# A change to a kernel

A Trainium2 kernel in raw Bass for eight cores. Each change is traced through the code before it is run; then its result is given, and at the end why.

## The inputs

From the reference program:

~~~python
D_MODEL = 2048
BATCH = 8
SEQ = 2048
DEPTH = 1
N_META = 16
POOL_WIDTH = D_MODEL // 2
POOL_WINDOWS = (2, 4, 8, 16)
N_POOL_GROUPS = len(POOL_WINDOWS)
POOL_GROUP_DIM = POOL_WIDTH // N_POOL_GROUPS
CONV_WIDTH = D_MODEL // 2
CONV_KERNEL = 31
D_FF = 4 * D_MODEL
IN_COLS = POOL_WIDTH + 2 * CONV_WIDTH + 2 * D_MODEL
RMS_EPS = 1e-6
LN_EPS = 1e-5
def setup_inputs(seed: int = 0) -> dict:
    key = jax.random.key(seed)
    ks = jax.random.split(key, 24)
    f32 = jnp.float32
    n = lambda k, shape, s: jax.random.normal(k, shape, f32) * s
    gain = lambda k, shape: 1.0 + 0.05 * jax.random.normal(k, shape, f32)
    return {
        "x": jax.random.normal(ks[0], (BATCH, SEQ, D_MODEL), f32),
        "meta": n(ks[1], (N_META, D_MODEL), 1.0),
        "g_pre_mix": gain(ks[2], (DEPTH, D_MODEL)),
        "w_in": n(ks[3], (DEPTH, D_MODEL, IN_COLS), D_MODEL ** -0.5),
        "w_pool_grp": n(ks[4], (DEPTH, N_POOL_GROUPS, POOL_GROUP_DIM, POOL_GROUP_DIM), POOL_GROUP_DIM ** -0.5),
        "pool_scale": gain(ks[5], (DEPTH, POOL_WIDTH)),
        "w_pool_out": n(ks[6], (DEPTH, POOL_WIDTH, D_MODEL), POOL_WIDTH ** -0.5),
        "w_dw": n(ks[7], (DEPTH, CONV_KERNEL, CONV_WIDTH), CONV_KERNEL ** -0.5),
        "b_dw": n(ks[8], (DEPTH, CONV_WIDTH), 0.02),
        "conv_ln_g": gain(ks[9], (DEPTH, CONV_WIDTH)),
        "conv_ln_b": n(ks[10], (DEPTH, CONV_WIDTH), 0.02),
        "w_conv_out": n(ks[11], (DEPTH, CONV_WIDTH, D_MODEL), CONV_WIDTH ** -0.5),
        "w_o": n(ks[12], (DEPTH, D_MODEL, D_MODEL), D_MODEL ** -0.5),
        "g_post_mix": gain(ks[13], (DEPTH, D_MODEL)),
        "g_pre_mlp": gain(ks[14], (DEPTH, D_MODEL)),
        "w_up": n(ks[15], (DEPTH, D_MODEL, D_FF), D_MODEL ** -0.5),
        "w_down": n(ks[16], (DEPTH, D_FF, D_MODEL), D_FF ** -0.5),
        "g_post_mlp": gain(ks[17], (DEPTH, D_MODEL)),
    }
~~~

## The kernel

This version passes the check below. Parts that the changes do not touch are left out, as marked.

~~~python
import contextlib
import numpy as np
import concourse.bass as bass
import concourse.mybir as mybir
from concourse.bass_utils import run_bass_kernel_spmd
F32 = mybir.dt.float32
BF16 = mybir.dt.bfloat16
AF = mybir.ActivationFunctionType
ALU = mybir.AluOpType
AX = mybir.AxisListType
D = 2048
SEQ = 2048
NMETA = 16
CW = 1024
KCONV = 31
TP = 1024
NPASS = SEQ // TP
RMS_EPS = 1e-6
# ... lines 19 to 30 left out
    def up(self, sem, *step):
        n = self.now.get(sem, 0) + 1
        self.now[sem] = n
        assert self.value.setdefault((sem,) + step, n) == n, (sem, step)
        return 1
    def at(self, sem, *step):
        if self.strict:
            return self.value[(sem,) + step]
        return self.value.get((sem,) + step, 1)
class Dry:
    def then_inc(self, sem, n):
        return self
    def wait_ge(self, sem, n):
        return self
# ... lines 45 to 48 left out
def build_program():
    nc = bass.Bass("TRN2", target_bir_lowering=False, dynamic_dma_scratch_size=DMA_SCRATCH)
    def din(name, shape):
        return nc.dram_tensor(name, list(shape), F32, kind="ExternalInput").ap()
    x_d = din("x", [16, 128, SEQ])
# ... lines 54 to 63 left out
    h_d = nc.dram_tensor("h_keep", [16, 128, SEQ], F32, kind="Internal").ap()
# ... lines 65 to 72 left out
        at = ptr[0]
# ... lines 74 to 76 left out
    wdw = cst[:, 0:248]
    gpm, gpl, gqm, gql = (cst[:, 248 + 16 * i:264 + 16 * i] for i in range(4))
    psc, bdw, lng, lnb = (cst[:, 312 + 8 * i:320 + 8 * i] for i in range(4))
# ... lines 80 to 83 left out
    wgrp = sb(room(4096), [128, 4, 2, 256], BF16, "wgrp")
# ... lines 85 to 93 left out
    U = sb(U0, [128, 2, 16, 512], BF16, "u")
    F = sb(F0, [128, 2, 16, 512], F32, "f")
# ... lines 96 to 98 left out
    hid = sb(H0, [128, 16, TP], BF16, "hid")
    cc = sb(H0, [128, 8, TP], F32, "cc")
    pB = [[sb(H0 + 4096 * j + 2048 * h, [128, 512], BF16, f"pB{j}_{h}") for j in range(8)] for h in range(2)]
    hsq = sb(H0, [128, 8, 512], F32, "hsq")
    vst = sb(H0 + 16384, [128, 2, TP], F32, "vst")
    sgst = sb(H0 + 24576, [128, 2, TP], F32, "sgst")
    aa = sb(A0, [128, 8, 1056], BF16, "aa")
    pA = sb(P0, [128, 8, TP], BF16, "pA")
    def piece(i, name):
        return sb(S0 + 2048 * i, [128, 512], F32, name)
# ... lines 109 to 120 left out
    i_r = [r_o, piece(7, "ri1")]
    xsq0 = [accY, accH]
    metaT = sb(S0 + 2048, [128, 16, 16], F32, "metaT")
    msq = sb(S0 + 3072, [128, 16, 16], F32, "msq")
# ... lines 125 to 127 left out
    mss = sb(S0 + 1536, [128, 16], F32, "mss")
    mrt = sb(S0 + 1600, [128, 16], F32, "mrt")
# ... lines 130 to 140 stand in the diff
    users = [[] for _ in range(8)]
    def add_tile(name, src, slot):
        i = len(tiles)
        tile_no[name] = i
        tiles.append(src)
# ... lines 146 to 150 left out
    for s in range(NPASS):
        ahead = [((kind, s, t), w_in_d[IN_AT[kind] + t]) for kind, t in FRONT]
# ... lines 153 to 157 left out
        for i, (name, src) in enumerate(ahead):
# ... lines 159 to 163 left out
        for i, (name, src) in enumerate(back):
# ... lines 165 to 169 left out
    def cols(s, h):
        return slice(s * TP + h * 512, s * TP + h * 512 + 512)
# ... lines 172 to 175 left out
    LAST = NPASS - 1
    T = Counts()
    BK = {}
    with contextlib.ExitStack() as es:
        def semaphore(name):
            return es.enter_context(nc.semaphore("s_" + name))
        mm_done, act_done, dve_done = semaphore("mm_done"), semaphore("act_done"), semaphore("dve_done")
        tile_in = [semaphore(f"tile{i}") for i in range(8)]
        x0_in = [semaphore(f"x0_{i}") for i in range(8)]
        x1_in = [semaphore(f"x1_{i}") for i in range(4)]
# ... lines 186 to 191 stand in the diff
        cst_in, meta_in, wgrp_in = (semaphore(n) for n in ("cst_in", "meta_in", "wgrp_in"))
# ... lines 193 to 203 stand in the diff
            def take(i, step, by):
                if freed[i] is not None:
# ... lines 206 to 210 left out
            def next_bank(step, by):
                i = ring[0] % 6
                ring[0] += 1
                return take(i, step, by)
            def arrive(name):
                i = tile_no[name]
                e.wait_ge(tile_in[slot_of[i]], 16 * slot_use[i])
                return slots[slot_of[i]]
            def leave(name):
                T.value[("mm", "tile", tile_no[name])] = T.now["mm"]
            def group(step, by, w, n, c0, nk, rhs, pace=None, cols_n=512):
                bk = next_bank(step, by)
                for k in range(nk):
                    if pace is not None:
                        pace(k)
                    inst = e.matmul(bk[:, 0:cols_n], lhsT=w[:, k * n + c0:k * n + c0 + 128], rhs=rhs(k), start=(k == 0),
                                    stop=(k == nk - 1))
                inst.then_inc(mm_done, T.up("mm", *step))
            def raw_tile(kind, h, w):
# ... lines 230 to 237 stand in the diff
                        if k == 15:
                            inst.then_inc(mm_done, T.up("mm", *steps[oc]))
            def meta_group(kind, j, w, c0, i):
                step = ("m" + kind, j)
                bk = take(6 + i, step, "act")
                for k in range(16):
                    inst = e.matmul(bk[:, 0:16], lhsT=w[:, k * 256 + c0:k * 256 + c0 + 128], rhs=uTm[:, k, :],
                                    start=(k == 0), stop=(k == 15))
                inst.then_inc(mm_done, T.up("mm", *step))
# ... lines 247 to 256 left out
            def in_tile(kind, s, t, w, halves):
                for h in halves:
                    for oc in range(2):
                        group((kind, s, 2 * t + oc, h), "act", w, 256, oc * 128, 16, lambda k: U[:, h, k, :], u_pace(s, h))
            def in_tile_pairs(kind, s, t, w):
                for oc in range(2):
                    for h in range(2):
                        group((kind, s, 2 * t + oc, h), "act", w, 256, oc * 128, 16, lambda k: U[:, h, k, :], u_pace(s, h))
# ... lines 265 to 268 left out
            for s in range(NPASS):
                if s == 0:
# ... lines 271 to 280 left out
                    for (kind, t), w in zip(RAW, held):
                        raw_tile(kind, 1, w)
                        if kind == "g":
                            e.wait_ge(dve_done, T.at("dve", "a0", 1, 15))
                            ones_sum(("N1", 0, 1), accH, "act")
                    e.wait_ge(dve_done, T.at("dve", "uTm"))
                    for (kind, t), w in zip(RAW, held):
# ... lines 288 to 300 stand in the diff
                    leave((kind, s, t))
                    if s > 0 and (kind, t) == ("v", 0):
                        e.wait_ge(dve_done, T.at("dve", "af", s - 1, 1, 15))
# ... lines 304 to 323 stand in the diff
                        e.wait_ge(act_done, T.at("act", "grp", s, 7, 1))
                    for j in (2 * pr, 2 * pr + 1):
                        group(("ya", s, h, j), "dve", w, 512, (j % 4) * 128, 8, lambda k: pA[:, k, h * 512:(h + 1) * 512])
                    if pr % 2 == 1:
                        leave(("po", s, h, pr // 2))
# ... lines 329 to 402 left out
                for g, (h, c0, n) in enumerate(groups(s)):
                    for t in range(8):
# ... lines 405 to 412 left out
                        if t == 0 and g > 0:
                            h0, d0, n0 = groups(s)[g - 1]
# ... lines 415 to 417 left out
            h, c0, n = groups(LAST)[last]
            e.wait_ge(dve_done, T.at("dve", "af", LAST, last, 15))
            ones_sum(("NF", LAST, last), (accY, accH)[h][:, c0:c0 + n], "act", 6, n)
        def scalar(e):
            def root(step, dst, n=512, bias=eps[:, 0:1]):
# ... lines 423 to 448 stand in the diff
                bk = bank_of(kind, s, j, h)
                half = slice(h * 512, (h + 1) * 512)
                if kind == "v":
                    if j >= 2:
                        e.wait_ge(dve_done, T.at("dve", "glu", s, j - 2))
                    e.activation(out=vst[:, j % 2, half], in_=bk, func=AF.Copy).then_inc(
                        act_done, T.up("act", "v", s, j, h))
                elif kind == "g":
                    if j >= 2:
                        e.wait_ge(dve_done, T.at("dve", "glu", s, j - 2))
                    e.activation(out=sgst[:, j % 2, half], in_=bk, func=AF.Sigmoid).then_inc(
                        act_done, T.up("act", "g", s, j, h))
                elif kind == "z":
                    if j >= 4:
                        e.wait_ge(dve_done, T.at("dve", "zkeep", s, j - 4))
                    elif s == 0:
                        e.wait_ge(dve_done, T.at("dve", "u", 0, 0, 15))
                    else:
                        e.wait_ge(out_kept[0], 64 * s)
# ... lines 468 to 477 stand in the diff
                e.wait_ge(mm_done, T.at("mm", "m" + kind, j))
                bk = bank_of("m" + kind, j)
                if kind == "v":
                    e.activation(out=vm[:, j, :], in_=bk[:, 0:16], func=AF.Copy).then_inc(act_done, T.up("act", "mv", j))
                elif kind == "g":
                    e.activation(out=sgm[:, j, :], in_=bk[:, 0:16], func=AF.Sigmoid).then_inc(
                        act_done, T.up("act", "mg", j))
                else:
                    e.activation(out=halo_z[:, j, :], in_=bk[:, 1:16], func=AF.Copy).then_inc(
                        act_done, T.up("act", "mz", j))
# ... lines 488 to 495 left out
            def ln_root(s, h):
                e.wait_ge(dve_done, T.at("dve", "lnq", s, h))
                e.activation(out=acq, in_=acq, func=AF.Sqrt, bias=eps[:, 1:2]).then_inc(act_done, T.up("act", "lnsd", s, h))
            def ln_silu(s, h, j):
                e.wait_ge(dve_done, T.at("dve", "lnscale", s, h, j))
                e.activation(out=pB[h][j], in_=cc[:, j, h * 512:(h + 1) * 512], func=AF.Silu, scale=lng[:, j:j + 1],
                             bias=lnb[:, j:j + 1]).then_inc(act_done, T.up("act", "pB", s, h, j))
            n_hq = 0
            for s in range(NPASS):
                if s == 0:
# ... lines 506 to 509 left out
                            e.activation(out=sgst[:, j, half], in_=sgst[:, j, half], func=AF.Sigmoid).then_inc(
                                act_done, T.up("act", "g", 0, j, h))
# ... lines 512 to 550 stand in the diff
                    if oc == 0:
                        e.wait_ge(dve_done, T.at("dve", "m", s, h, 15))
                    bk = bank_of("y", s, h, oc)
                    e.activation(out=F[:, h, oc, :], in_=bk, func=AF.Copy).then_inc(act_done, T.up("act", "yc", s, h, oc))
                    e.activation(out=bk, in_=bk, func=AF.Square).then_inc(act_done, T.up("act", "yq", s, h, oc))
# ... lines 556 to 567 left out
                def relu(q, jj, h, n):
                    e.wait_ge(mm_done, T.at("mm", "up", s, q, jj, h))
                    if n >= NRS:
                        e.wait_ge(dve_done, T.at("dve", "rs", s, n - NRS))
                    e.activation(out=rs[n % NRS], in_=bank_of("up", s, q, jj, h), func=AF.Relu).then_inc(
                        act_done, T.up("act", "up", s, q, jj, h))
# ... lines 574 to 580 stand in the diff
                    ln_silu(s, 1, j)
                root(("NO", s, 0), r_o)
# ... lines 583 to 615 left out
                for q in range(1, 4):
                    for jj in range(16):
# ... lines 618 to 620 left out
                        if q == 1 and jj == 1:
                            for h in range(2):
                                e.wait_ge(mm_done, T.at("mm", "NH", s, h))
                                e.activation(out=e4[h], in_=bank_of("NH", s, h), func=AF.Square,
                                             scale=4.0 * RMS_EPS ** 0.5 / D, bias=eps[:, 2:3]).then_inc(
                                    act_done, T.up("act", "NH", s, h))
                        if q == 2 and jj == 1 and s + 1 < NPASS:
                            root(("N1", s + 1, 0), n_r[0])
                            root(("N1", s + 1, 1), n_r[1])
# ... lines 630 to 636 stand in the diff
                            e.activation(out=banks[7], in_=rowX[r % 3], func=AF.Square).then_inc(
                                act_done, T.up("act", "q1", s + 1, h, k))
                for g, (h, c0, w) in enumerate(groups(s)):
                    for oc in range(16):
                        part = F[:, h, oc, c0:c0 + w]
# ... lines 642 to 651 left out
            h, c0, w = groups(LAST)[last]
            root(("NF", LAST, last), e4[h][:, c0:c0 + w], w, bias=0.0)
        def vector(e):
            def add(out, a, b, *step):
                return e.tensor_tensor(out=out, in0=a, in1=b, op=ALU.add).then_inc(dve_done, T.up("dve", *step))
# ... lines 657 to 661 left out
            e.memset(eps[:, 0:1], RMS_EPS)
            e.memset(eps[:, 1:2], LN_EPS)
# ... lines 664 to 673 stand in the diff
                acc = xsq0[h]
                e.wait_ge(act_done, T.at("act", "q0", h, k))
                if k > 1:
                    e.wait_ge(dve_done, T.at("dve", "a0", h, k - 1))
                add(acc, acc, hsq[:, (h * 16 + k) % 8, :], "a0", h, k)
            def scaled(h, k):
                if k == 0:
                    e.wait_ge(mm_done, T.at("mm", "z", 0, 1, h))
                e.scalar_tensor_tensor(out=U[:, h, k, :], in0=F[:, h, k, :], scalar=gpm[:, k:k + 1], in1=i_r[h],
                                       op0=ALU.mult, op1=ALU.mult).then_inc(dve_done, T.up("dve", "u", 0, h, k))
            def raw_evict(kind, h):
                half = slice(h * 512, (h + 1) * 512)
# ... lines 686 to 692 stand in the diff
                    e.tensor_tensor(out=out, in0=bank_of(kind, 0, j, h), in1=i_r[h], op=ALU.mult).then_inc(
                        dve_done, T.up("dve", kind, 0, j, h))
# ... lines 695 to 728 stand in the diff
            for k in range(16):
                scaled(1, k)
            raw_evict("z", 1)
            def tail(s, h, k):
                if k < 16:
# ... lines 734 to 743 stand in the diff
                e.wait_ge(act_done, T.at("act", "fg", LAST, g, 4 * i + 3))
                e.tensor_tensor(out=part, in0=part, in1=e4[h][:, c0:c0 + w].unsqueeze(1).broadcast_to([128, 4, w]),
                                op=ALU.mult).then_inc(dve_done, T.up("dve", "fr", LAST, g, i))
                if c0 == 0:
# ... lines 748 to 750 left out
            for s in range(NPASS):
# ... lines 752 to 755 left out
                def glu(j):
# ... lines 757 to 771 left out
                    if s + 1 < NPASS:
                        e.wait_ge(dve_done, T.at("dve", "ahalo", s, j))
                        e.tensor_copy(out=halo_a[:, j, :], in_=aa[:, j, 1024:1054]).then_inc(
                            dve_done, T.up("dve", "akeep", s, j))
                def tap(j, k, c0, n):
# ... lines 777 to 790 stand in the diff
                    for k in range(k0, k1):
# ... lines 792 to 799 stand in the diff
                        e.wait_ge(dve_done, T.at("dve", "z", s, j, 1))
# ... lines 801 to 806 left out
                    src = z
                    for i in range(j // 2 + 1):
# ... lines 809 to 811 left out
                        src = pt[i % 2]
# ... lines 813 to 816 left out
                def sum_c(h, j):
                    half = slice(h * 512, (h + 1) * 512)
                    e.wait_ge(dve_done, T.at("dve", "tap", s, j, h, KCONV - 1))
                    if j > 1:
                        e.wait_ge(dve_done, T.at("dve", "acs", s, h, j - 1))
                    add(acs, cc[:, 0, half] if j == 1 else acs, cc[:, j, half], "acs", s, h, j)
                def sum_q(h, j):
                    e.wait_ge(act_done, T.at("act", "csq", s, h, j))
                    if j > 1:
                        e.wait_ge(dve_done, T.at("dve", "acq", s, h, j - 1))
                    add(acq, acq, csq[j % 2], "acq", s, h, j)
# ... lines 828 to 890 left out
                def square_hid(q, jj, h, n):
                    e.wait_ge(act_done, T.at("act", "up", s, q, jj, h))
                    e.tensor_tensor(out=hid[:, jj, h * 512:(h + 1) * 512], in0=rs[n % NRS], in1=rs[n % NRS],
                                    op=ALU.mult).then_inc(dve_done, T.up("dve", "hid", s, q, jj, h))
# ... lines 895 to 922 stand in the diff
                sum_q(0, 5)
                sum_c(0, 6)
# ... lines 925 to 957 stand in the diff
                gate_a(1, 0)
# ... lines 959 to 993 left out
                for q in range(1, 4):
# ... lines 995 to 1001 left out
                    if q < 3:
                        for oc in range(16):
                            for h in range(2):
# ... lines 1005 to 1007 left out
                                if q == 1 and s + 1 < NPASS:
                                    i = oc * 2 + h
                                    hh, k = i // 16, i % 16
# ... lines 1011 to 1017 left out
                def f_sum(g, oc):
                    h, c0, w = groups(s)[g]
                    acc = (accY, accH)[h][:, c0:c0 + w]
                    e.wait_ge(act_done, T.at("act", "fq", s, g, oc))
                    if oc > 0:
                        e.wait_ge(dve_done, T.at("dve", "af", s, g, oc - 1))
                    add(acc, bank_of("dn3", s, g, oc)[:, 0:w], e4[h][:, c0:c0 + w] if oc == 0 else acc, "af", s, g, oc)
# ... lines 1025 to 1033 stand in the diff
                    for oc in range(17):
                        if oc < 16:
                            part = F[:, h, oc, c0:c0 + w]
                            e.wait_ge(mm_done, T.at("mm", "dn3", s, g, oc))
# ... lines 1038 to 1054 left out
            h, c0, w = groups(LAST)[last]
            inverse(e4[h][:, c0:c0 + w], "NF", LAST, last)
            for i in range(4):
                last_tail(last, i)
# ... lines 1059 to 1069 stand in the diff
                    e.wait_ge(mm_done, T.at("mm", "tile", slot_before[i]))
                if i in after_conv:
                    for j in (4, 5, 6, 7):
                        e.wait_ge(dve_done, T.at("dve", "tap", after_conv[i], j, 1, KCONV - 1))
                if i in after_pool:
                    e.wait_ge(mm_done, T.at("mm", "ya", after_pool[i], 1, 15))
                e.dma_start(out=slots[slot_of[i]], in_=src).then_inc(tile_in[slot_of[i]], 16)
        def sync(e):
            e.dma_start(out=cst, in_=cst_d).then_inc(cst_in, 16)
            for g in range(8):
# ... lines 1080 to 1085 stand in the diff
            def keep_out(s, h, g):
# ... lines 1087 to 1104 stand in the diff
                    if k >= 8:
                        e.wait_ge(dve_done, T.at("dve", "h", s, 0, k - 8))
# ... lines 1107 to 1133 stand in the diff
            e.wait_ge(mm_done, T.at("mm", "up", LAST, 3, 15, 1))
            def last_rows(h, i):
                e.dma_start(out=rowU[:, 4 * i:4 * i + 4, :],
                            in_=h_d[4 * i:4 * i + 4].rearrange("k p t -> p k t")[:, :, cols(LAST, h)]).then_inc(
# ... lines 1138 to 1199 left out
~~~

## The check

Each version is built for the chip and then run in the instruction-level simulator with its race detector on. The run must end, and the outputs must be finite and agree with the reference within bounds. A version can fail by a data race, a semaphore race, a deadlock, NaN or inf, wrong values, a read of memory that it has not written, or a refusal by the build. The simulator fills memory that was never written with NaN and refuses most reads of bytes that still belong to an earlier tile.

## Change 1, to the kernel above

~~~diff
--- before.py
+++ after.py
@@ -130,11 +130,13 @@
     rowA = [cc[:, i, 0:512] for i in range(8)]
     rowB = [sb(H0 + 16384 + 2048 * i, [128, 512], F32, f"rowB{i}") for i in range(8)]
     rowX = [piece(2 + i, f"rowX{i}") for i in range(3)]
+    rowV = [piece(2 + i, f"rowV{i}") for i in range(6)]
     rowU = sb(U0, [128, 16, 512], F32, "rowU")
     banks = [nc.alloc_psum_tensor(f"pb{i}", [128, 512], F32).ap() for i in range(8)]
-    GATES = [(kind, t) for t in range(8) for kind in ("ga", "gb")]
-    FRONT = [("v", 0), ("g", 0), ("z", 0), ("z", 1), ("v", 1), ("g", 1), ("z", 2), ("z", 3), ("v", 2), ("g", 2),
-             ("v", 3), ("g", 3)] + GATES
+    GATES = [(kind, t) for t in range(8) for kind in ("ga", "gb") if (kind, t) != ("gb", 1)]
+    FRONT = [("v", 0), ("g", 0), ("z", 0), ("z", 1), ("gb", 1), ("v", 1), ("g", 1), ("z", 2), ("z", 3), ("v", 2),
+             ("g", 2), ("v", 3), ("g", 3)] + GATES
+    FULL, LATE = (0, 1, 2, 3, 4, 5), (6, 7)
     IN_AT = {"z": 0, "v": 4, "g": 8, "ga": 12, "gb": 20}
     RAW = FRONT[:3]
     tiles, tile_no, slot_of, slot_use, slot_before = [], {}, [], [], []
@@ -186,6 +188,7 @@
         rowA_in = [semaphore(f"rowA{i}") for i in range(8)]
         rowB_in = [semaphore(f"rowB{i}") for i in range(8)]
         rowX_in = [semaphore(f"rowX{i}") for i in range(3)]
+        rowV_in = [semaphore(f"rowV{i}") for i in range(6)]
         rowU_in = [semaphore(f"rowU{i}") for i in range(4)]
         h_kept = [semaphore(f"h_kept{i}") for i in range(2)]
         out_kept = [semaphore(f"out_kept{i}") for i in range(2)]
@@ -193,11 +196,10 @@
         block = es.enter_context(nc.Block())
         def bank_of(*step):
             return banks[BK.get(step, 0)]
-        def rowX_no(kind, s, h, k):
-            per_pass = 64 + 32
-            at = {"X": 0, "U": 32, "H": 64}[kind]
-            assert s < LAST or kind != "H"
-            return (s - 1 if kind != "H" else s) * per_pass + at + h * 16 + k
+        def rowX_no(s, h, k):
+            return (s - 1) * 32 + h * 16 + k
+        def rowV_no(kind, s, h, k):
+            return ((s - 1) * 64 if kind == "U" else s * 64 + 32) + h * 16 + k
         def tensor(e):
             ring = [0]
             freed = [None] * 8
@@ -230,8 +232,10 @@
                 steps = [(kind, 0, oc, h) for oc in range(2)]
                 bks = [next_bank(step, "dve") for step in steps]
                 for k in range(16):
-                    if kind == "v":
+                    if kind == "v" and h == 0:
                         e.wait_ge(dve_done, T.at("dve", "ux", h, k))
+                    elif kind == "v":
+                        e.wait_ge(act_done, T.at("act", "ux", h, k))
                     for oc in range(2):
                         inst = e.matmul(bks[oc], lhsT=w[:, k * 256 + oc * 128:k * 256 + oc * 128 + 128], rhs=U[:, h, k, :],
                                         start=(k == 0), stop=(k == 15))
@@ -288,13 +292,31 @@
                         for oc in range(2):
                             meta_group(kind, oc, w, oc * 128, oc)
                         leave((kind, 0, t))
-                n_gate = 0
-                for kind, t in FRONT[3 if s == 0 else 0:]:
+                    pair = [(kind, t, arrive((kind, 0, t))) for kind, t in FRONT[3:5]]
+                    for h in range(2):
+                        for kind, t, w in pair:
+                            in_tile(kind, 0, t, w, (h,))
+                    for oc in range(2):
+                        meta_group("z", 2 + oc, pair[0][2], oc * 128, oc)
+                    for kind, t, w in pair:
+                        leave((kind, 0, t))
+                def group_maps():
+                    if s == 0:
+                        e.wait_ge(wgrp_in, 16)
+                    for g in range(4):
+                        e.wait_ge(dve_done, T.at("dve", "dsb", s, 2 * g + 1))
+                        for h in range(2):
+                            for dj in range(2):
+                                bk = next_bank(("grp", s, 2 * g + dj, h), "act")
+                                for kc in range(2):
+                                    inst = e.matmul(bk, lhsT=wgrp[:, g, kc, dj * 128:(dj + 1) * 128],
+                                                    rhs=pA[:, 2 * g + kc, h * 512:(h + 1) * 512], start=(kc == 0),
+                                                    stop=(kc == 1))
+                                inst.then_inc(mm_done, T.up("mm", "grp", s, 2 * g + dj, h))
+                n_gate = 1 if s == 0 else 0
+                for kind, t in FRONT[5 if s == 0 else 0:]:
                     w = arrive((kind, s, t))
-                    if s == 0 and (kind, t) == ("z", 1):
-                        in_tile(kind, s, t, w, (0, 1))
-                    else:
-                        in_tile_pairs(kind, s, t, w)
+                    in_tile_pairs(kind, s, t, w)
                     if s == 0 and kind in ("v", "g", "z"):
                         for oc in range(2):
                             meta_group(kind, 2 * t + oc, w, oc * 128, oc)
@@ -304,20 +326,10 @@
                         ones_sum(("NF", s - 1, 1), accH, "act")
                     if kind in ("ga", "gb"):
                         n_gate += 1
-                        if n_gate == 13:
+                        if n_gate == 11:
+                            group_maps()
+                        if n_gate == (15 if s == 0 else 14):
                             ln_sums(s, 0)
-                if s == 0:
-                    e.wait_ge(wgrp_in, 16)
-                for g in range(4):
-                    e.wait_ge(dve_done, T.at("dve", "dsb", s, 2 * g + 1))
-                    for h in range(2):
-                        for dj in range(2):
-                            bk = next_bank(("grp", s, 2 * g + dj, h), "act")
-                            for kc in range(2):
-                                inst = e.matmul(bk, lhsT=wgrp[:, g, kc, dj * 128:(dj + 1) * 128],
-                                                rhs=pA[:, 2 * g + kc, h * 512:(h + 1) * 512], start=(kc == 0),
-                                                stop=(kc == 1))
-                            inst.then_inc(mm_done, T.up("mm", "grp", s, 2 * g + dj, h))
                 def pooled(h, pr):
                     w = arrive(("po", s, h, pr // 2))
                     if pr == 0 and h == 0:
@@ -423,26 +435,34 @@
                 e.wait_ge(mm_done, T.at("mm", *step))
                 e.activation(out=dst, in_=bank_of(*step)[:, 0:n], func=AF.Sqrt, scale=1.0 / D,
                              bias=bias).then_inc(act_done, T.up("act", *step))
+            def x_square(h, k):
+                n = h * 16 + k
+                if k == 0:
+                    dst = xsq0[h]
+                else:
+                    if n >= 8 and (n - 8) % 16:
+                        e.wait_ge(dve_done, T.at("dve", "a0", (n - 8) // 16, (n - 8) % 16))
+                    dst = hsq[:, n % 8, :]
+                e.activation(out=dst, in_=F[:, h, k, :], func=AF.Square).then_inc(act_done, T.up("act", "q0", h, k))
             e.wait_ge(dve_done, T.at("dve", "consts"))
-            for h in range(2):
-                for k in range(16):
-                    if h == 0:
-                        e.wait_ge(x0_in[k // 2], 16)
-                    else:
-                        e.wait_ge(x1_in[k // 4], 16)
-                    n = h * 16 + k
-                    if k == 0:
-                        dst = xsq0[h]
-                    else:
-                        if n >= 8 and (n - 8) % 16:
-                            e.wait_ge(dve_done, T.at("dve", "a0", (n - 8) // 16, (n - 8) % 16))
-                        dst = hsq[:, n % 8, :]
-                    e.activation(out=dst, in_=F[:, h, k, :], func=AF.Square).then_inc(act_done, T.up("act", "q0", h, k))
-                if h == 0:
-                    e.wait_ge(meta_in, 16)
-                    e.activation(out=msq, in_=metaT, func=AF.Square).then_inc(act_done, T.up("act", "msq"))
-                    root(("N1", 0, 0), i_r[0])
-                    root(("NM",), mrt, 16)
+            e.wait_ge(cst_in, 16)
+            for k in range(16):
+                e.wait_ge(x0_in[k // 2], 16)
+                x_square(0, k)
+            e.wait_ge(meta_in, 16)
+            e.activation(out=msq, in_=metaT, func=AF.Square).then_inc(act_done, T.up("act", "msq"))
+            for k in range(8):
+                e.wait_ge(x1_in[k // 4], 16)
+                e.activation(out=U[:, 1, k, :], in_=F[:, 1, k, :], func=AF.Copy, scale=gpm[:, k:k + 1]).then_inc(
+                    act_done, T.up("act", "ux", 1, k))
+            root(("N1", 0, 0), i_r[0])
+            root(("NM",), mrt, 16)
+            for k in range(8, 16):
+                e.wait_ge(x1_in[k // 4], 16)
+                e.activation(out=U[:, 1, k, :], in_=F[:, 1, k, :], func=AF.Copy, scale=gpm[:, k:k + 1]).then_inc(
+                    act_done, T.up("act", "ux", 1, k))
+            for k in range(16):
+                x_square(1, k)
             root(("N1", 0, 1), i_r[1])
             def in_evict(kind, s, j, h):
                 e.wait_ge(mm_done, T.at("mm", kind, s, j, h))
@@ -468,10 +488,13 @@
                     e.activation(out=zx[j % 4][:, 15 + h * 512:527 + h * 512], in_=bk, func=AF.Copy).then_inc(
                         act_done, T.up("act", "z", s, j, h))
                 else:
-                    if j == 0:
+                    if j == 2 and kind == "gb":
+                        if s == 0:
+                            e.wait_ge(dve_done, T.at("dve", "u", 0, h, 15))
+                        else:
+                            e.wait_ge(out_kept[h], 64 * s)
+                    elif j == 0:
                         e.wait_ge(dve_done, T.at("dve", "zkeep", s, 7))
-                        if s > 0:
-                            e.wait_ge(out_kept[1], 64 * s)
                     e.activation(out=(gsa if kind == "ga" else gsb)[h][:, j, :], in_=bk, func=AF.Sigmoid).then_inc(
                         act_done, T.up("act", kind, s, j, h))
             def meta_evict(kind, j):
@@ -512,39 +535,62 @@
                     for kind, t in RAW:
                         for j in range(2):
                             meta_evict(kind, j)
+                def first_tap(j):
+                    e.wait_ge(dve_done, T.at("dve", "ahalo", s, j))
+                    e.activation(out=cc[:, j, :], in_=aa[:, j, 0:TP], func=AF.Identity,
+                                 scale=wdw[:, j * KCONV:j * KCONV + 1], bias=bdw[:, j:j + 1]).then_inc(
+                        act_done, T.up("act", "tap0", s, j))
+                def group_evict():
+                    for g in range(4):
+                        for h in range(2):
+                            e.wait_ge(mm_done, T.at("mm", "grp", s, 2 * g + 1, h))
+                            for dj in range(2):
+                                j = 2 * g + dj
+                                e.activation(out=pA[:, j, h * 512:(h + 1) * 512], in_=bank_of("grp", s, j, h),
+                                             func=AF.Copy, scale=psc[:, j:j + 1]).then_inc(
+                                    act_done, T.up("act", "grp", s, j, h))
                 n_gate = 0
-                for kind, t in FRONT[3 if s == 0 else 0:]:
-                    if s == 0 and (kind, t) == ("z", 1):
+                if s == 0:
+                    for h in range(2):
+                        for kind, t in FRONT[3:5]:
+                            for oc in range(2):
+                                in_evict(kind, 0, 2 * t + oc, h)
+                        if h == 0:
+                            first_tap(0)
+                            first_tap(1)
+                    for oc in range(2):
+                        meta_evict("z", 2 + oc)
+                    n_gate = 1
+                for kind, t in FRONT[5 if s == 0 else 0:]:
+                    for oc in range(2):
                         for h in range(2):
-                            for oc in range(2):
-                                in_evict(kind, s, 2 * t + oc, h)
-                    else:
-                        for oc in range(2):
-                            for h in range(2):
-                                in_evict(kind, s, 2 * t + oc, h)
+                            in_evict(kind, s, 2 * t + oc, h)
                     if s == 0 and kind in ("v", "g", "z"):
                         for oc in range(2):
                             meta_evict(kind, 2 * t + oc)
                     if s > 0 and (kind, t) == ("v", 0):
                         root(("NF", s - 1, 1), e4[1], bias=0.0)
+                    if s > 0 and (kind, t) == ("z", 1):
+                        first_tap(0)
+                        first_tap(1)
+                    if (kind, t) == ("z", 3):
+                        first_tap(2)
+                        first_tap(3)
                     if kind in ("ga", "gb"):
                         n_gate += 1
-                        if n_gate in (1, 6, 9, 12):
-                            j = {1: 0, 6: 2, 9: 4, 12: 6}[n_gate]
+                        if n_gate in (4, 6):
+                            first_tap(n_gate)
+                            first_tap(n_gate + 1)
+                        if n_gate in (3, 8, 12, 15):
+                            j = {3: 0, 8: 2, 12: 4, 15: 6}[n_gate] if s == 0 else {3: 0, 8: 2, 12: 4, 15: 6}[n_gate]
                             conv_square(s, 0, j)
                             conv_square(s, 0, j + 1)
-                        if n_gate == 14:
-                            ln_root(s, 0)
-                for g in range(4):
-                    for h in range(2):
-                        e.wait_ge(mm_done, T.at("mm", "grp", s, 2 * g + 1, h))
-                        for dj in range(2):
-                            j = 2 * g + dj
-                            e.activation(out=pA[:, j, h * 512:(h + 1) * 512], in_=bank_of("grp", s, j, h), func=AF.Copy,
-                                         scale=psc[:, j:j + 1]).then_inc(act_done, T.up("act", "grp", s, j, h))
-                    ln_silu(s, 0, 2 * g)
-                    ln_silu(s, 0, 2 * g + 1)
-                for j in range(4):
+                        if n_gate == 11:
+                            group_evict()
+                ln_root(s, 0)
+                for j in range(8):
+                    ln_silu(s, 0, j)
+                for j in range(6):
                     conv_square(s, 1, j)
                 def y_evict(h, oc):
                     e.wait_ge(mm_done, T.at("mm", "y", s, h, oc))
@@ -574,7 +620,7 @@
                 for oc in range(16):
                     y_evict(0, oc)
                     if oc == 11:
-                        for j in range(4, 8):
+                        for j in LATE:
                             conv_square(s, 1, j)
                 ln_root(s, 1)
                 for j in range(8):
@@ -630,7 +676,7 @@
                     if q == 1 and s + 1 < NPASS:
                         for i in range(32):
                             h, k = i // 16, i % 16
-                            r = rowX_no("X", s + 1, h, k)
+                            r = rowX_no(s + 1, h, k)
                             e.wait_ge(rowX_in[r % 3], 16 * (r // 3 + 1))
                             if i > 0:
                                 e.wait_ge(dve_done, T.at("dve", "a1", s + 1, (i - 1) // 16, (i - 1) % 16))
@@ -664,10 +710,7 @@
             e.memset(eps[:, 2:3], 4.0 * RMS_EPS ** 1.5)
             e.memset(halo_a, 0.0).then_inc(dve_done, T.up("dve", "consts"))
             def raw_u(h, k):
-                if h == 0:
-                    e.wait_ge(x0_in[k // 2], 16)
-                else:
-                    e.wait_ge(x1_in[k // 4], 16)
+                e.wait_ge(x0_in[k // 2], 16)
                 e.tensor_scalar(out=U[:, h, k, :], in0=F[:, h, k, :], scalar1=gpm[:, k:k + 1], scalar2=None,
                                 op0=ALU.mult).then_inc(dve_done, T.up("dve", "ux", h, k))
             def x_sum(h, k):
@@ -686,7 +729,7 @@
                 for j in range(2):
                     e.wait_ge(mm_done, T.at("mm", kind, 0, j, h))
                     if kind == "z":
-                        e.wait_ge(dve_done, T.at("dve", "u", 0, 0, 15))
+                        e.wait_ge(dve_done, T.at("dve", "u", 0, 0, 4))
                         out = zx[j][:, 15 + h * 512:527 + h * 512]
                     else:
                         out = (vst if kind == "v" else sgst)[:, j, half]
@@ -695,34 +738,30 @@
             e.wait_ge(cst_in, 16)
             for k in range(16):
                 raw_u(0, k)
-                if k >= 5:
-                    x_sum(0, k - 4)
-            for k in range(12, 16):
+                if k >= 10:
+                    x_sum(0, k - 9)
+            for k in range(7, 16):
                 x_sum(0, k)
             e.wait_ge(act_done, T.at("act", "msq"))
             e.tensor_reduce(out=mss, in_=msq.rearrange("p k t -> p t k"), axis=AX.X, op=ALU.add).then_inc(
                 dve_done, T.up("dve", "mss"))
-            for k in range(4):
-                raw_u(1, k)
             inverse(i_r[0], "N1", 0, 0)
             raw_evict("v", 0)
             raw_evict("g", 0)
-            for k in range(4, 12):
-                raw_u(1, k)
             inverse(mrt, "NM")
             e.tensor_tensor(out=msq, in0=metaT, in1=mrt.unsqueeze(1).broadcast_to([128, 16, 16]), op=ALU.mult).then_inc(
                 dve_done, T.up("dve", "mscale"))
             e.wait_ge(dve_done, T.at("dve", "mscale"))
             e.tensor_tensor(out=uTm, in0=msq, in1=gpm.unsqueeze(2).broadcast_to([128, 16, 16]), op=ALU.mult).then_inc(
                 dve_done, T.up("dve", "uTm"))
-            for k in range(1, 12):
-                x_sum(1, k)
-            for k in range(12, 16):
-                raw_u(1, k)
-                x_sum(1, k)
-            for k in range(16):
+            for k in range(5):
                 scaled(0, k)
             raw_evict("z", 0)
+            for k in range(5, 16):
+                scaled(0, k)
+                x_sum(1, k - 4)
+            for k in range(12, 16):
+                x_sum(1, k)
             inverse(i_r[1], "N1", 0, 1)
             raw_evict("v", 1)
             raw_evict("g", 1)
@@ -734,10 +773,10 @@
                     e.scalar_tensor_tensor(out=F[:, h, k, :], in0=F[:, h, k, :], scalar=gql[:, k:k + 1], in1=e4[h],
                                            op0=ALU.mult, op1=ALU.mult).then_inc(dve_done, T.up("dve", "fr", s, h, k))
                 if k > 0:
-                    n = rowX_no("H", s, h, k - 1)
-                    e.wait_ge(rowX_in[n % 3], 16 * (n // 3 + 1))
+                    n = rowV_no("H", s, h, k - 1)
+                    e.wait_ge(rowV_in[n % 6], 16 * (n // 6 + 1))
                     e.wait_ge(dve_done, T.at("dve", "fr", s, h, k - 1))
-                    add(F[:, h, k - 1, :], F[:, h, k - 1, :], rowX[n % 3], "fin", s, h, k - 1)
+                    add(F[:, h, k - 1, :], F[:, h, k - 1, :], rowV[n % 6], "fin", s, h, k - 1)
             def last_tail(g, i):
                 h, c0, w = groups(LAST)[g]
                 part = F[:, h, 4 * i:4 * i + 4, c0:c0 + w]
@@ -777,14 +816,12 @@
                     w = wdw[:, j * KCONV + k:j * KCONV + k + 1]
                     out = cc[:, j, c0:c0 + n]
                     h = 0 if n == 512 and c0 == 0 else 1
-                    if k == 0:
-                        e.wait_ge(dve_done, T.at("dve", "ahalo", s, j))
-                        e.tensor_scalar(out=out, in0=aa[:, j, c0:c0 + n], scalar1=w, scalar2=bdw[:, j:j + 1],
-                                        op0=ALU.mult, op1=ALU.add).then_inc(dve_done, T.up("dve", "tap", s, j, h, 0))
+                    if k == 1:
+                        e.wait_ge(act_done, T.at("act", "tap0", s, j))
                     else:
                         e.wait_ge(dve_done, T.at("dve", "tap", s, j, h, k - 1))
-                        e.scalar_tensor_tensor(out=out, in0=aa[:, j, c0 + k:c0 + k + n], scalar=w, in1=out, op0=ALU.mult,
-                                               op1=ALU.add).then_inc(dve_done, T.up("dve", "tap", s, j, h, k))
+                    e.scalar_tensor_tensor(out=out, in0=aa[:, j, c0 + k:c0 + k + n], scalar=w, in1=out, op0=ALU.mult,
+                                           op1=ALU.add).then_inc(dve_done, T.up("dve", "tap", s, j, h, k))
                     if n == TP:
                         T.value[("dve", "tap", s, j, 0, k)] = T.now.get("dve", 1)
                 def taps(js, k0, k1):
@@ -792,8 +829,8 @@
                         for j in js:
                             tap(j, k, 0, TP)
                 def half_taps(h, js, n0, n1):
-                    for n in range(n0, min(n1, KCONV * len(js))):
-                        tap(js[n % len(js)], n // len(js), h * 512, 512)
+                    for n in range(n0, min(n1, (KCONV - 1) * len(js))):
+                        tap(js[n % len(js)], 1 + n // len(js), h * 512, 512)
                 def pool(j):
                     z = zx[j % 4]
                     if s == 0 and j < 2:
@@ -895,28 +932,28 @@
                     T.value[("dve", "rs", s, n)] = T.now.get("dve", 1)
                 glu(0)
                 glu(1)
-                taps((0, 1), 0, 16)
+                taps((0, 1), 1, 16)
                 for j in range(4):
                     pool(j)
                 glu(2)
                 glu(3)
                 taps((0, 1), 16, KCONV)
+                glu(4)
+                glu(5)
                 for j in range(4, 8):
                     pool(j)
-                glu(4)
-                glu(5)
-                taps((2, 3), 0, 16)
+                taps((2, 3), 1, 10)
                 glu(6)
                 glu(7)
-                taps((2, 3), 16, KCONV)
+                taps((2, 3), 10, KCONV)
                 sum_c(0, 1)
                 sum_q(0, 1)
-                half_taps(0, (4, 5), 0, 64)
+                taps((4, 5), 1, KCONV)
                 sum_c(0, 2)
                 sum_c(0, 3)
                 sum_q(0, 2)
                 sum_q(0, 3)
-                half_taps(0, (6, 7), 0, 64)
+                half_taps(0, LATE, 0, 60)
                 sum_c(0, 4)
                 sum_c(0, 5)
                 sum_q(0, 4)
@@ -925,33 +962,29 @@
                 sum_c(0, 7)
                 sum_q(0, 6)
                 sum_q(0, 7)
-                late = (4, 5, 6, 7)
-                half_taps(1, late, 0, 12)
+                ahead = 4 if s == 0 else 16
+                half_taps(1, LATE, 0, ahead)
                 ln_stats(0)
-                half_taps(1, late, 12, 16)
+                half_taps(1, LATE, ahead, ahead + 4)
                 inverse(acq, "lnsd", s, 0)
                 for j in range(9):
                     if j < 8:
                         ln_shift(0, j)
                     if j > 0:
                         ln_scale(0, j - 1)
-                half_taps(1, late, 16, 28)
                 for pr in range(8):
                     gate_a(0, pr)
-                    half_taps(1, late, 28 + 4 * pr, 30 + 4 * pr)
+                    if 1 <= pr < 6:
+                        sum_c(1, pr)
+                        sum_q(1, pr)
+                    else:
+                        half_taps(1, LATE, ahead + 4 + 2 * (pr if pr == 0 else pr - 5), ahead + 6 + 2 * (pr if pr == 0 else pr - 5))
                     gate_b(0, pr)
-                    half_taps(1, late, 30 + 4 * pr, 32 + 4 * pr)
-                sum_c(1, 1)
-                sum_c(1, 2)
-                sum_c(1, 3)
-                sum_q(1, 1)
-                sum_q(1, 2)
-                sum_q(1, 3)
                 for oc in range(16):
-                    half_taps(1, late, 60 + 7 * oc, 67 + 7 * oc)
+                    half_taps(1, LATE, ahead + 10 + 5 * oc, ahead + 15 + 5 * oc)
                     y_sum(0, oc)
                     if oc == 9:
-                        for j in (4, 5, 6, 7):
+                        for j in LATE:
                             sum_c(1, j)
                             sum_q(1, j)
                 ln_stats(1)
@@ -1025,9 +1058,9 @@
                     T.value[("dve", "dn3", s, g, oc)] = T.now.get("dve", 1)
                 def next_u(i):
                     h, k = i // 16, i % 16
-                    r = rowX_no("U", s + 1, h, k)
-                    e.wait_ge(rowX_in[r % 3], 16 * (r // 3 + 1))
-                    e.scalar_tensor_tensor(out=U[:, h, k, :], in0=rowX[r % 3], scalar=gpm[:, k:k + 1],
+                    r = rowV_no("U", s + 1, h, k)
+                    e.wait_ge(rowV_in[r % 6], 16 * (r // 6 + 1))
+                    e.scalar_tensor_tensor(out=U[:, h, k, :], in0=rowV[r % 6], scalar=gpm[:, k:k + 1],
                                            in1=n_r[h], op0=ALU.mult, op1=ALU.mult).then_inc(
                         dve_done, T.up("dve", "u", s + 1, h, k))
                 for g, (h, c0, w) in enumerate(groups(s)):
@@ -1059,11 +1092,11 @@
         def gpsimd(e):
             for i, src in enumerate(tiles):
                 if i == 1:
-                    e.wait_ge(x0_in[5], 16)
+                    e.wait_ge(x0_in[2], 16)
                 if i == 2:
                     e.wait_ge(x0_in[7], 16)
                 if i == 3:
-                    e.wait_ge(x1_in[2], 16)
+                    e.wait_ge(x1_in[1], 16)
                 if i == 5:
                     e.dma_start(out=wgrp.rearrange("p a b c -> p (a b c)"), in_=w_grp_d).then_inc(wgrp_in, 16)
                 if slot_before[i] is not None:
@@ -1080,6 +1113,7 @@
                 e.dma_start(out=F[:, 0, 2 * g:2 * g + 2, :],
                             in_=x_d[2 * g:2 * g + 2].rearrange("k p t -> p k t")[:, :, cols(0, 0)]).then_inc(x0_in[g], 16)
             e.dma_start(out=metaT.rearrange("p k t -> p (k t)"), in_=meta_d).then_inc(meta_in, 16)
+            e.wait_ge(tile_in[1], 16)
             for g in range(4):
                 e.dma_start(out=F[:, 1, 4 * g:4 * g + 4, :],
                             in_=x_d[4 * g:4 * g + 4].rearrange("k p t -> p k t")[:, :, cols(0, 1)]).then_inc(x1_in[g], 16)
@@ -1087,18 +1121,21 @@
                 e.wait_ge(dve_done, T.at("dve", "fin", s, h, 4 * g + 3))
                 e.dma_start(out=out_d[4 * g:4 * g + 4].rearrange("k p t -> p k t")[:, :, cols(s, h)],
                             in_=F[:, h, 4 * g:4 * g + 4, :]).then_inc(out_kept[h], 16)
-            def row_x(kind, s, h, k, src):
-                n = rowX_no(kind, s, h, k)
+            def row_x(s, h, k):
+                n = rowX_no(s, h, k)
                 if n >= 3:
-                    at = (n - 3) % 96
-                    p, hh, kk = (n - 3) // 96, at % 32 // 16, at % 16
+                    e.wait_ge(act_done, T.at("act", "q1", s, (n - 3) % 32 // 16, (n - 3) % 16))
+                e.dma_start(out=rowX[n % 3], in_=x_d[k][:, cols(s, h)]).then_inc(rowX_in[n % 3], 16)
+            def row_v(kind, s, h, k):
+                n = rowV_no(kind, s, h, k)
+                if n >= 6:
+                    p, at = (n - 6) // 64, (n - 6) % 64
                     if at < 32:
-                        e.wait_ge(act_done, T.at("act", "q1", p + 1, hh, kk))
-                    elif at < 64:
-                        e.wait_ge(dve_done, T.at("dve", "u", p + 1, hh, kk))
+                        e.wait_ge(dve_done, T.at("dve", "u", p + 1, at // 16, at % 16))
                     else:
-                        e.wait_ge(dve_done, T.at("dve", "fin", p, hh, kk))
-                e.dma_start(out=rowX[n % 3], in_=src[k][:, cols(s, h)]).then_inc(rowX_in[n % 3], 16)
+                        e.wait_ge(dve_done, T.at("dve", "fin", p, at % 32 // 16, at % 16))
+                src = x_d if kind == "U" else h_d
+                e.dma_start(out=rowV[n % 6], in_=src[k][:, cols(s, h)]).then_inc(rowV_in[n % 6], 16)
             for s in range(NPASS):
                 e.wait_ge(mm_done, T.at("mm", "yb", s, 0, 15))
                 for k in range(16):
@@ -1107,27 +1144,28 @@
                     e.dma_start(out=rowA[k % 8], in_=x_d[k][:, cols(s, 0)]).then_inc(rowA_in[k % 8], 16)
                 e.wait_ge(mm_done, T.at("mm", "yb", s, 1, 15))
                 for k in range(16):
-                    if k == 8:
-                        e.wait_ge(dve_done, T.at("dve", "h", s, 0, 15))
-                        e.dma_start(out=h_d.rearrange("k p t -> p k t")[:, :, cols(s, 0)], in_=F[:, 0, :, :]).then_inc(
-                            h_kept[0], 16)
                     if k < 8:
                         e.wait_ge(dve_done, T.at("dve", "h", s, 0, 12 + k // 2))
                     else:
                         e.wait_ge(dve_done, T.at("dve", "h", s, 1, k - 8))
                     e.dma_start(out=rowB[k % 8], in_=x_d[k][:, cols(s, 1)]).then_inc(rowB_in[k % 8], 16)
+                e.dma_start(out=h_d.rearrange("k p t -> p k t")[:, :, cols(s, 0)], in_=F[:, 0, :, :]).then_inc(
+                    h_kept[0], 16)
                 e.wait_ge(dve_done, T.at("dve", "h", s, 1, 15))
                 e.dma_start(out=h_d.rearrange("k p t -> p k t")[:, :, cols(s, 1)], in_=F[:, 1, :, :]).then_inc(
                     h_kept[1], 16)
                 if s < LAST:
                     e.wait_ge(dve_done, T.at("dve", "ah", s, 1, 15))
-                    for kind in ("X", "U"):
-                        for h in range(2):
-                            for k in range(16):
-                                row_x(kind, s + 1, h, k, x_d)
                     for h in range(2):
                         for k in range(16):
-                            row_x("H", s, h, k, h_d)
+                            row_x(s + 1, h, k)
+                    e.wait_ge(dve_done, T.at("dve", "hid", s, 3, 15, 1))
+                    for h in range(2):
+                        for k in range(16):
+                            row_v("U", s + 1, h, k)
+                    for h in range(2):
+                        for k in range(16):
+                            row_v("H", s, h, k)
                             if k % 4 == 3 and k > 3:
                                 keep_out(s, h, k // 4 - 1)
                         keep_out(s, h, 3)
~~~

### Trace

Step 1. The hunks in order.
- Names: `rowV` = pieces 2..7. `FRONT` gets `("gb", 1)` at index 4; `FULL`, `LATE` are new.
- Semaphores: six `rowV_in`. `rowX_no` now counts only the square loads; `rowV_no` counts U and H.
- Tensor: raw v with h=1 waits on act `ux`. z1 and gb1 run by halves, `group_maps` moves to gate 11, `ln_sums` to gate 15 or 14.
- Scalar: `ux` copies for h=1 and a regrouped `x_square`. The `out_kept` waits move to gb j=2. `first_tap(j)` writes `cc[:, j, :]`. `group_evict` and the `conv_square` places move.
- Vector: `raw_u` only for h=0, z eviction after `u` 4, tails on `rowV`. Taps start at k=1, and glu/pool/tap/sum are reordered.
- Gpsimd: waits on x0 and x1 change indices.
- Sync: wait on `tile_in[1]`, h_d store of half 0 later, `row_x` and `row_v` split.

Step 2. Numbering of `rowV`. U for pass 1 is n = 0..31; H for pass 0 is 0*64+32+h*16+k = 32..63, which is the issue order. n=6 waits `u` 1,0,0; n=32 has at=26 and waits `u` 1,1,10; n=38 has at=32 and waits `fin` 0,0,0; n=63 has at=57 and waits `fin` 0,1,9. Thresholds are 16*(n//6+1), one load in flight per slot. `keep_out(s,0,0)` after k=7 needs `fin` 0..3, whose rows are already issued. No cycle appears here.

Step 3. Do `rowV[0..2]` overwrite `rowX[0..2]`, the same pieces? The last squares, i=29..31, are read by scalar in q=1. Row_v starts after `e.wait_ge(dve_done, T.at("dve", "hid", s, 3, 15, 1))`. That `square_hid` waits on act `up` of q=3, which scalar issues after the q=1 squares, and the ACT queue is strict FIFO. Ordered. The other occupants of pieces 5..7, but for `ri1` on piece 7, are in left-out lines.

Step 4. Raw z. `zx[j]` takes at least 15+1024 floats, 4156 bytes; two take 8312. If they start at F0 (declaration left out), they cover F rows 0..4, 10240 bytes, and the wait on `u` 0,0,4 matches. gb j=2,3 would lie in `gsb` rows 2..3, past a four-`zx` span of 16624 bytes if `gsb[0]` starts at 16384. Declarations of `zx`, `gsb` and `pt` are left out, so this rests open.

Step 5. h=1 `ux` by scalar. It waits `x1_in[k//4]` and `cst_in`, writes U[:,1,k] as bf16, and tensor waits act `ux` 1,k. `scaled(1, k)` on vector overwrites U[:,1,k] after `mm z 0,1,1`, whose own matmuls follow those for v. Closed by `e.wait_ge(mm_done, T.at("mm", "z", 0, 1, h))`. ACTIVATE with a per-partition scale is a legal form.

Step 6. `first_tap` operands: `aa[:, j, 0:TP]` in bf16, scale and bias as [128,1] slices, output fp32 in SBUF. Legal. Vector's k=1 tap waits act `tap0`. The instruction now writes `cc` from another engine, so every other reader of those bytes needs an order with it.

Step 7. Bytes under `cc`. `cc = sb(H0, [128, 8, TP], F32)` puts cc[j] at H0+4096j. `vst = sb(H0 + 16384, [128, 2, TP], F32)` has vst[:,0] at H0+16384 = cc[4] and vst[:,1] at H0+20480 = cc[5]. `sgst` at H0+24576 gives cc[6] and cc[7]. `hsq` at H0 lies under cc[0..3].
- first_tap(0), pass 0: `hsq` readers are the `x_sum` calls, all earlier on vector than `glu(0)`. The wait on `ahalo` 0,0 covers them if that copy is in `glu`, as `akeep`'s wait on it inside `glu` indicates.
- first_tap(0), pass 1: `hid` readers, the dn3 matmuls, are awaited by vector in its evictions of pass 0. Also covered.

Step 8. first_tap(4). Is vst[:,0] dead when cc[4] is written? Scalar in pass 0 goes through FRONT: v3 evicts j=6 to vst[:,0] and j=7 to vst[:,1]; g3 does the same in `sgst`. Those waits are `glu` j-2, that is `glu` 4 and 5. The readers of the new values are `glu(6)` and `glu(7)`.

Then the gates. n_gate starts at 1; ga0 makes 2, gb0 makes 3, ga1 makes 4. At ga0 j=0 the wait is `zkeep` s,7. At n_gate 3 there is `conv_square(s, 0, 0)` and `(s, 0, 1)`. At 4:
`if n_gate in (4, 6): first_tap(n_gate); first_tap(n_gate + 1)`.
first_tap(4) waits only on `T.at("dve", "ahalo", s, j)` with j=4.

Step 9. Vector's order: `glu(4)`, `glu(5)`, `pool(4..7)`, `taps((2, 3), 1, 10)`, then `glu(6)`, `glu(7)`. `ahalo` 4 and `zkeep` 7 are both reached before the 18 full-width taps, and `glu(6)` stands behind those taps. Could another wait of scalar before first_tap(4) imply `glu(6)`?
- The evictions of ga0, gb0 and ga1 wait on `mm`. Those matmuls use weights and U; their banks are freed by "act".
- `conv_square(s,0,0)` and `(s,0,1)` square cc[0] and cc[1], finished by `taps((0, 1), 16, KCONV)`, before `glu(4)`. Its body is left out. Its companions `sum_q(0, 1)` and later stand after `glu(7)`, but with j=0 and 1 it has no j-2 buffer from this half to await.
- `group_maps` and its `dsb` waits come at gate 11, too late.
No printed wait reaches `glu(6)`.

Step 10. The consequence. Scalar's ACTIVATE writes 4096 bytes at H0+16384 while vector's `glu(6)` still has to read v for j=6 from vst[:,0]. first_tap(5) does the same to vst[:,1] against `glu(7)`. In the old code the k=0 tap of 4 and 5 was a vector instruction after `glu(7)`, so queue order plus waits protected it. Three gate tiles take tens of microseconds on TensorE, comparable with the 18 taps, so the actual values may be right or wrong; the missing order is there on any schedule.

Step 11. first_tap(6) and (7) at gate 6. They write cc[6] and cc[7], the `sgst` halves. first_tap(6) waits `ahalo` 6, after `glu(6)`'s read of sgst[:,0]; first_tap(7) waits `ahalo` 7. These are ordered, unlike 4 and 5.

Step 12. Half taps of `LATE`, half 1: 30*2 = 60 taps. Pass 0: 4+4, then pr=0,6,7 give positions 8..14, and oc from 14 by 5 reaches 64 at oc=9, before `sum_c(1, 6)`. Pass 1 starts at 26 and ends sooner. Complete.

Step 13. The sync store of half 0 into h_d now follows the rowB loop; k=15 waits `h` s,1,7, later than `h` s,0,15. Its data is ready.

Step 14. Weighing: the unordered pair of Step 8 is met in pass 0, at gate 4, and is independent of timing. Steps 3 and 4 leave layout questions that would also show as races. The forecast is that the race detector reports scalar's write of cc[4] against vector's access of vst[:,0], ahead of any comparison of values.

Verdict before the run: it fails with a data race (chance of passing: 8 in 100).

### Result

The version failed with a data race.

~~~text
RaceCondition: Single-core race (core 0)
WRITE(cc_26_68) without proper synchronization with prior op READ(vst_44_86) which is DVE instruction #249, but this WRITE is only synchronized with DVE instructions through #229.
Prior Instruction I-19623 : DVE TensorTensor out=[dt.bfloat16@aa_46_88_set+6366:[[8448, 128], [1, 1024]]] in=[dt.float32@vst_44_86_set:[[2048, 128], [1, 1024]], dt.float32@sgst_45_87_set:[[2048, 128], [1, 1024]]] op=AluOpType.mult  update:S[s_dve_done]++1
Current Instruction I-16848 : ACT Activation out=[dt.float32@cc_26_68_set+4096:[[8192, 128], [1, 1024]]] in=[dt.bfloat16@aa_46_88_set+4224:[[8448, 128], [1, 1024]], dt.float32@cst_1_43_set+324:[[344, 128], [1, 1]], dt.float32@cst_1_43_set+124:[[344, 128], [1, 1]], 0] func=ActivationFunctionType.Identity  update:S[s_act_done]++1
~~~

## Trying a fix

Steps 8 to 10 found it: offset 4096 is `cc[4]`, written by `first_tap(4)`; DVE #249 is `glu(6)` reading `vst[:,0]`, and scalar is synchronized only through #229. Taps 4 to 7 need `glu` waits. Pass 1's `ln_sums` at gate 14 likely deadlocks against gate 15's squares.

~~~diff
--- before.py
+++ after.py
@@ -329,5 +329,5 @@
                         if n_gate == 11:
                             group_maps()
-                        if n_gate == (15 if s == 0 else 14):
+                        if n_gate == 15:
                             ln_sums(s, 0)
                 def pooled(h, pr):
@@ -537,4 +537,6 @@
                             meta_evict(kind, j)
                 def first_tap(j):
+                    if j >= 4:
+                        e.wait_ge(dve_done, T.at("dve", "glu", s, min(j + 2, 7)))
                     e.wait_ge(dve_done, T.at("dve", "ahalo", s, j))
                     e.activation(out=cc[:, j, :], in_=aa[:, j, 0:TP], func=AF.Identity,
~~~

Vector reaches `glu(6)` and `glu(7)` before any tap of 4 or 5, and their inputs are evicted before gate 4, so the waits close both `vst` races without a cycle. With gate 15, `conv_square` 6 and 7 no longer need a tile queued behind `ln_sums` in pass 1; pass 0 already uses that order. The main risk left is a hidden overlap of `rowV`, `zx` or `gsb`, whose neighbours are declared in left-out lines. Chance of passing: 74 in 100.

The patched version passed the check.

The run confirms that the added waits end the reported race; it was not run on a chip. It cures the fault: the tap of `cc[4]` now follows its last `vst` reader. "Taps 4 to 7 need `glu` waits" is false for 6 and 7: `first_tap(5)` already holds ACT for `glu(7)`. The gate hunk guesses at the left-out body of `ln_sums` and is not proven alone; it gives up the earlier sums in pass 1.

## Why change 1 failed

The deciding rule is the Trainium skill's: engines have separate instruction streams and are ordered only through semaphores. A wait on the producer of the tap's input says nothing of a later reader of its output bytes. Before the change, tap 0 of j=4 stood in the vector queue behind `glu(7)` and behind vector's own waits for taps of j=2 and 3 issued after `glu(7)`, so it came after both reads. A chip has no such order either: if ACT runs ahead, `glu(6)` multiplies the tap result in place of v. How often that would happen is not run.

The trace in hindsight. The forecast was right, and by the real cause. Steps 8 and 9 decided it, and both hold.

Step 7 inferred the `ahalo` copy's place from the `akeep` lines. Step 9 rested on the unprinted body of `conv_square`, and the message confirms it. The doubts in Steps 3 and 4 over piece and `zx`/`gsb` layout stand in unchanged lines of the patched version, so they are settled for the simulator only.

The trace did not weigh one place. In pass 1 `ln_sums` stood at gate 14, while the squares of j=6 and 7 waited for gate 15, whose matmuls follow it. That is likely a deadlock behind the race. The patched version moves these sums to gate 15, so no run met it, and the body of `ln_sums` is left out.

To carry over. When an operation moves to another engine, list every tile that shares its output bytes, and check that its own wait, or one earlier in its queue, follows the last read and the last write of each earlier tile, not just the producer of its input.
